# A change to a kernel

A Trainium2 kernel in Tile. Each change is traced through the code before it is run; then its result is given, and at the end why.

## The inputs

From the reference program:

~~~python
D_MODEL = 2048
BATCH = 1
SEQ = 512
DEPTH = 2
PLE_DIM = 256
FOX_HEADS = 16
FOX_HEAD_DIM = 64
FOX_W = FOX_HEADS * FOX_HEAD_DIM
Q_BLOCK = 128
RWKV_HEADS = 16
RWKV_HEAD_SIZE = 64
RWKV_W = RWKV_HEADS * RWKV_HEAD_SIZE
RWKV_DECAY_LORA = 64
RWKV_ICLR_LORA = 64
RWKV_SHIFT_COLS = 3 * RWKV_W + RWKV_DECAY_LORA + RWKV_ICLR_LORA
AB_COLS = 4 * FOX_W + FOX_HEADS + RWKV_SHIFT_COLS + RWKV_W
AB_OUT = FOX_W + RWKV_W
GMLP_W = D_MODEL
GMLP_GROUPS = 16
GMLP_GROUP_CH = GMLP_W // GMLP_GROUPS
GMLP_CHUNK = 128
C_COLS = 3 * GMLP_W
N_AB_LAYERS = (DEPTH + 1) // 2
N_C_LAYERS = DEPTH // 2
RMS_EPS = 1e-6
LN_EPS = 1e-5
RWKV_GN_EPS = 64e-5
kernel_name = 'hybrid_fox_rwkv7_gmlp_sandwich_ple'
_drawn_inputs = setup_inputs
def setup_inputs(seed: int = 0) -> dict:
    key = jax.random.key(seed)
    ks = iter(jax.random.split(key, 40))
    nrm = lambda shape, scale: scale * jax.random.normal(next(ks), shape, jnp.float32)
    uni = lambda shape, lo, hi: jax.random.uniform(next(ks), shape, jnp.float32, lo, hi)
    E, C = N_AB_LAYERS, N_C_LAYERS
    return {
        'x': nrm((BATCH, SEQ, D_MODEL), 1.0),
        'p': nrm((DEPTH, BATCH, SEQ, PLE_DIM), 1.0),
        'norm_pre': 1.0 + nrm((DEPTH, D_MODEL), 0.02),
        'norm_post': 1.0 + nrm((DEPTH, D_MODEL), 0.02),
        'ab_w_in': nrm((E, D_MODEL, AB_COLS), D_MODEL ** -0.5),
        'fox_f_bias': uni((E, FOX_HEADS), 1.0, 5.0),
        'rwkv_mu': uni((E, RWKV_SHIFT_COLS), 0.0, 1.0),
        'rwkv_w0': uni((E, RWKV_W), -6.0, 1.0),
        'rwkv_w2': nrm((E, RWKV_DECAY_LORA, RWKV_W), 0.1),
        'rwkv_a0': nrm((E, RWKV_W), 0.1),
        'rwkv_a2': nrm((E, RWKV_ICLR_LORA, RWKV_W), 0.1),
        'rwkv_k_k': 0.85 + nrm((E, RWKV_W), 0.05),
        'rwkv_k_a': 1.0 + nrm((E, RWKV_W), 0.05),
        'rwkv_r_k': nrm((E, RWKV_HEADS, RWKV_HEAD_SIZE), 0.1),
        'rwkv_ln_g': 1.0 + nrm((E, RWKV_W), 0.02),
        'rwkv_ln_b': nrm((E, RWKV_W), 0.02),
        'ab_w_out': nrm((E, AB_OUT, D_MODEL), AB_OUT ** -0.5),
        'c_w_in': nrm((C, D_MODEL, C_COLS), D_MODEL ** -0.5),
        'c_ln_g': 1.0 + nrm((C, GMLP_W), 0.02),
        'c_ln_b': nrm((C, GMLP_W), 0.02),
        'c_w_s': nrm((C, GMLP_GROUPS, GMLP_CHUNK, GMLP_CHUNK), GMLP_CHUNK ** -0.5),
        'c_b_s': 1.0 + nrm((C, GMLP_GROUPS, GMLP_CHUNK), 0.01),
        'c_w_out': nrm((C, GMLP_W, D_MODEL), GMLP_W ** -0.5),
        'ple_w_proj': nrm((DEPTH, PLE_DIM, D_MODEL), PLE_DIM ** -0.5),
        'ple_w_gate': nrm((DEPTH, D_MODEL, D_MODEL), D_MODEL ** -0.5),
    }
def setup_inputs(seed=0):
    import zlib
    import numpy as np
    out = dict(_drawn_inputs(seed))
    spreads = {}
    factors = {'norm_post': 3.005,
     'rwkv_ln_g': 3.903,
     'rwkv_ln_b': 3.858,
     'c_ln_g': 8.0,
     'c_ln_b': 8.0,
     'c_b_s': 8.0}
    for name, (base, spread) in spreads.items():
        noise = np.random.default_rng([zlib.crc32(name.encode()), seed]).standard_normal(out[name].shape)
        drawn = base * np.exp(spread * noise) if base else spread * noise
        out[name] = __import__('jax').numpy.asarray(drawn.astype(out[name].dtype))
    for name, factor in factors.items():
        out[name] = (out[name] * factor).astype(out[name].dtype)
    return out
~~~

## The kernel

This version passes the check below. Parts that the changes do not touch are left out, as marked.

~~~python
import math
from collections import deque
from contextlib import ExitStack, nullcontext
import concourse.bass as bass
import concourse.tile as tile
from concourse import mybir
from concourse.masks import make_identity
F32 = mybir.dt.float32
F32R = mybir.dt.float32r
AF = mybir.ActivationFunctionType
ALU = mybir.AluOpType
AX = mybir.AxisListType
PSUM = bass.MemoryType.PSUM
P = 128
T = 512
D = 2048
KT = D // P
HP = 100000
GC = 4
# ... lines 20 to 24 left out
LNSET = "natural_log_exp_and_others"
# ... lines 26 to 32 left out
even = lambda n, first, last: [WIN * (first + (last - first) * k / (n - 1)) for k in range(n)]
# ... lines 34 to 44 left out
BLOCKS = [slice(n, n + 32) for n in range(0, P, 32)]
WPRI = HP + HP // 2
# ... lines 47 to 49 left out
BUFS = {
    "r": 2, "k": 2, "v": 3, "rkb": 3, "Pd": 1, "PC": 3, "GR": 4, "AM": 1, "BKt": 2, "SV": 2,
    "UV": 2, "pp": 1, "g": 1, "Bs": 2, "AT": 1, "X": 1, "M": 1, "R": 1, "T": 1, "Yt": 2, "tm0": 1, "tm1": 1,
}
def f(ap):
    return ap.bitcast(F32)
FIRST = lambda a, b, end=(3, 4, 7): [
    (b, 1, False), (a, 1, True), (b, 2, True), (a, 2, True),
# ... lines 58 to 63 stand in the diff
        self.E, self.H, self.acc, self.R, self.done = {}, {}, {}, {}, set()
class Net:
    def __init__(self, tc, ins, out):
        self.tc = tc
        self.nc = tc.nc
        self.i = ins
        self.out = out
        self.n = 0
        self.ntm = 0
    def nm(self, s):
        self.n += 1
        return f"{s}_{self.n}"
    def t(self, pool, shape, tag, dt=F32, bufs=None):
        if bufs is None:
            bufs = BUFS.get(tag)
        if bufs is None:
            return pool.tile(shape, dt, tag=tag, name=self.nm(tag))
        return pool.tile(shape, dt, tag=tag, name=self.nm(tag), bufs=bufs)
# ... lines 82 to 84 left out
    def constants(self, cp, sp):
        nc, i = self.nc, self.i
        self.ident = self.t(cp, [P, P], "ident")
        make_identity(nc, self.ident)
        self.ones = self.t(cp, [P, P], "ones")
        nc.vector.memset(self.ones, 1.0)
        self.epsc = self.t(cp, [P, 4], "epsc")
        for j, v in enumerate((RMS_EPS, LN_EPS, GN_EPS, 1.0)):
# ... lines 93 to 113 left out
    def column_rows(self, n, cp, ps, tag, turn=lambda eng, op, *args: op(*args)):
        nc = self.nc
        grp, rows, st = self.grp
        pt = self.t(ps, [P, 512], tag)
# ... lines 118 to 149 left out
    def dense_fm(self, wap, c0, xhi, xlo, ps, kts=None):
        nc = self.nc
        nk = len(xhi)
        acc = self.t(ps, [P, T], "mm")
        for k, hi, lo in self.stream(wap, c0, P, kts or list(range(nk)), None):
# ... lines 155 to 175 left out
    def dense_tm(self, wap, c0, n, xhi, xlo, ps, tag="mm", pre=None, behind=1):
# ... lines 177 to 179 left out
        for k, hi, lo in self.led(self.stream(wap, c0, n, list(range(nk)), None), nk, pre):
# ... lines 181 to 183 left out
            for m in range(4):
                for j, hi, lo in rows:
                    xh = xhi[j][:, m * P : (m + 1) * P]
                    xl = xlo[j][:, m * P : (m + 1) * P]
# ... lines 188 to 216 left out
        for tl in self.AR + self.Tfin:
# ... lines 218 to 221 left out
        for tl, base in ((strict, -1), (incl, 0), (small, -1)):
# ... lines 223 to 253 left out
    def parts(self, src, pool, tag):
        nc = self.nc
        hi = self.t(pool, [P, T], tag + "h", F32R)
        lo = self.t(pool, [P, T], tag + "l", F32R)
# ... lines 258 to 262 left out
        acc = self.t(ps, [P, T], "pp")
        for j, part in enumerate(parts):
# ... lines 265 to 275 left out
    def lora_mm(self, q, ps, tag="pp"):
        nc = self.nc
        acc = self.t(ps, [P, T], tag)
# ... lines 279 to 281 left out
    def ln_exp(self, x, src, pre, post, after=None):
# ... lines 283 to 296 left out
        nc.scalar.activation(out, acc, AF.Copy, scale=om)
# ... lines 298 to 300 left out
    def rwkv_prep(self, pr, st, wp, ps):
# ... lines 302 to 307 left out
        sg = self.t(wp, [P, T], "sg")
        nc.scalar.activation(sg, pz, AF.Sigmoid, bias=col("rwkv_w0"))
# ... lines 310 to 312 left out
        last = nc.scalar.activation(a, pa, AF.Sigmoid, bias=col("rwkv_a0"))
# ... lines 314 to 320 left out
        sq = self.t(wp, [P, T], "gn")
        nc.scalar.activation(sq, kk, AF.Square)
        yield
        sq = self.parts(sq, wp, "bs")
# ... lines 325 to 355 left out
    def rwkv_ops(self, st, h, wp):
# ... lines 357 to 363 left out
        parts = [slice(0, 64), slice(64, 128)]
# ... lines 365 to 378 left out
    def rwkv_head(self, st, h, wp, ps):
# ... lines 380 to 385 left out
        AT, A32, off, flip = (x[:, h * GC : h * GC + GC] for x in st["hd"])
# ... lines 387 to 409 left out
    def rwkv_tokens(self, st, h, wp, ps):
# ... lines 411 to 423 left out
        SV = self.t(wp, [P, GC, 2, 64], "SV")
# ... lines 425 to 428 left out
        sv = SV.rearrange("p (m a) q i -> p m a q i", a=2)
        for a, src in enumerate((slice(0, 64), slice(64, 128))):
# ... lines 431 to 436 left out
    def rwkv_inverse(self, st, wp, ps):
# ... lines 438 to 454 left out
        for b in (2, 8):
# ... lines 456 to 470 left out
            W = self.t(wp, shape, "M")
# ... lines 472 to 497 left out
    def rwkv_chain(self, st, h, wp, ps):
# ... lines 499 to 503 left out
        for e in range(GC):
            cc = h * GC + e
            SV = SVg[:, e]
# ... lines 507 to 536 left out
    def rwkv_fin(self, pr, st, wp, ps):
# ... lines 538 to 543 left out
        sq = self.t(wp, [P, T], "gn")
        nc.scalar.activation(sq, Yt, AF.Square)
        yield
        sq = self.parts(sq, wp, "bs")
# ... lines 548 to 563 left out
    def rwkv_all(self, dense, first, wp, ps):
# ... lines 565 to 575 left out
        def ahead():
# ... lines 577 to 583 left out
        ops = lambda pr, h: self.rwkv_ops(sts[pr], h, wp)
# ... lines 585 to 590 left out
        lead, at = [], 0.5
# ... lines 592 to 599 left out
        for _ in range(EARLY[0]):
            ahead()
        todo = []
        def put(pr, n, step):
            todo.append((1 + 2 * WIN * pr + n, step))
        def run(pr, make, *args_places):
            *args, places = args_places
            gen = []
            def step():
# ... lines 609 to 619 left out
        for pr in range(8):
# ... lines 621 to 639 left out
        for pr, n in enumerate(BESIDE):
# ... lines 641 to 646 left out
        for _ in range(EARLY[1]):
            ahead()
        self.weave([])
    def fox_setup(self, W, xhi, xlo, cp, wp, ps):
        nc, i = self.nc, self.i
        H = 16
        raw = self.t(self.wraw, [P, 1024], "raw")[:, : KT * H].rearrange("p (k c) -> p k c", c=H)
        nc.sync.dma_start(raw, W[:, C_FA : C_FA + H].rearrange("(k p) c -> p k c", p=P))
        parts = []
# ... lines 656 to 663 left out
        acc = self.t(ps, [P, T], "mm")
# ... lines 665 to 677 left out
        nc.scalar.activation(e, e, AF.Exp, scale=-1.0)
# ... lines 679 to 686 left out
        pt = self.t(ps, [P, 4, H], self.tm())
# ... lines 688 to 694 left out
    def fox_load(self, pr, cols, dense, wp, ps):
        nc = self.nc
        aq, ak, av = [lambda c=c: dense(c) for c in cols]
        place = lambda j: self.slot("yh", (1 - pr % 2) * 8 + j)
        Q, KH, KL, V = ([place(2 * j + q) for q in range(2)] for j in range(4))
        halves = [slice(0, 64), slice(64, 128)]
        acc = ak()
        for q, own in enumerate(halves):
# ... lines 703 to 706 left out
        acc = aq()
        for q, own in enumerate(halves):
# ... lines 709 to 725 left out
    def fox_pair(self, pr, ld, y, scale, wp, ps):
        ld, tokens = ld
        GAP, FS, FT, FV, FW = (n * scale for n in FOX)
        side = [(FW, tokens)]
        for q, head in enumerate(zip(*ld)):
            st = {}
            for b in range(4):
                n = 4 * q + b
                at = GAP * n + (1.5 if pr == 0 else 0)
# ... lines 735 to 738 left out
    def fox_scores(self, h, b, st, head, wp, ps):
        nc = self.nc
        Q, KH, KL, _ = head
# ... lines 742 to 745 left out
        W = (b + 1) * P
# ... lines 747 to 751 left out
        first = ExitStack()
# ... lines 753 to 770 left out
    def fox_probs(self, b, st, wp, ps):
        nc = self.nc
        s, W = st["s", b], (b + 1) * P
        pt = self.t(ps, [P, T], self.tm())
        for m in range(b + 1):
            nc.tensor.transpose(pt[:, m * P : (m + 1) * P], s[:, m * P : (m + 1) * P], self.ident)
        p4 = pt[:, :W].rearrange("p (m t) -> p m t", t=P)
        hi, lo = (x[:, 0 : b + 1, b, :] for x in st["PT"])
        with self.tc.high_priority(SPRI):
            nc.scalar.copy(hi, p4)
            nc.vector.tensor_tensor(lo, p4, f(hi), ALU.subtract)
    def fox_values(self, q, st, head, y, ps):
        nc = self.nc
        own, oth = (slice(x * 64, x * 64 + 64) for x in (q, 1 - q))
# ... lines 785 to 792 left out
        nc.scalar.copy(y[own], po[oth])
        nc.vector.tensor_tensor(y[own], y[own], po[own], ALU.add)
    def row_rstd(self, acc, dst, after):
        n = acc.shape[0]
        self.ln_exp(dst, acc, dict(bias=self.epsc[0:n, 0:1], scale=1.0 / D), -0.5, after)
    def ple_x(self, layer, dp, ps):
        nc = self.nc
        pt_in = self.t(self.wraw, [P, 1024], "raw").rearrange("p (m c) -> p m c", c=256)
        nc.sync.dma_start(pt_in, self.i["p"][layer, 0].rearrange("(m p) c -> p m c", p=P))
        his, los = [], []
        for j in range(2):
# ... lines 804 to 815 stand in the diff
            los.append(lo)
        return his, los
    def slot(self, kind, n, dt=F32R):
        pool = self.xp if kind == "xl" else self.ya
        return self.t(pool, [P, T], f"{kind}{n}", dt)
    def xh(self, n, dt=F32R):
        if n % 4 == 0:
            self.xhb = self.t(self.xp, [P, 4, T], f"xh{n // 4}", dt)
        return self.xhb[:, n % 4, :]
    def x_pair(self, n):
        return self.xh(n), self.slot("xl", n)
    def finish(self, src, hi, lo):
        nc = self.nc
        nc.scalar.copy(hi, src)
        nc.vector.tensor_tensor(lo, src, f(hi), ALU.subtract)
    def gated(self, n, t, wp, tag, place):
        g = self.t(wp, [P, T], tag)
        self.nc.vector.tensor_tensor(g, self.y[n], t, ALU.mult)
        hi, lo = place(n)
        self.finish(g, hi, lo)
        return hi, lo
    def dense_all(self, wap, c0, ops, ps, wide=1, pre=None, kts=None):
        nc = self.nc
        xhi, xlo = ops
        nk = KT if pre is not None else len(xhi)
        for g in range(wide):
            accs = [self.t(ps, [P, T], "mm") for _ in range(4)]
            src = self.stream(wap, c0 + g * T, T, kts or list(range(nk)), None)
            for k, hi, lo in self.led(src, nk, None if g else pre):
# ... lines 845 to 853 left out
    def post_norm(self, wap, gname, ops, keep, ps, wp, early, filler, kts=None, pre=None):
        nc, tc = self.nc, self.tc
        accq = None
        for n, acc in self.dense_all(wap, 0, ops, ps, 3, pre, kts):
            accq = self.add_sq(accq, acc, n, wp)
            last = keep(n, acc, gname[:, n : n + 1])
            early(n)
        next(filler)
        with tc.high_priority(HP):
            pt = self.t(ps, [P, T], "mm")
            nc.tensor.matmul(pt, self.ones, accq, start=True, stop=True)
            self.row_rstd(pt, self.rstdB, last)
        for _ in filler:
            pass
    def run(self):
        tc = self.tc
        with ExitStack() as ctx:
            pool = lambda name, bufs: ctx.enter_context(tc.tile_pool(name=name, bufs=bufs))
            cp, xp = pool("cp", 1), pool("xp", 1)
            self.wraw, self.wsp = pool("wraw", 2), pool("wsp", 4)
            self.xp = xp
            dp = ctx.enter_context(tc.tile_pool(name="dp", bufs=1, space=bass.MemoryType.DRAM))
# ... lines 876 to 890 left out
    def rest(self, cp):
        nc, tc, i = self.nc, self.tc, self.i
        npre, npost = self.cols["norm_pre"], self.cols["norm_post"]
        with ExitStack() as ctx:
# ... lines 895 to 898 left out
            h, xs = [], {}
            with ExitStack() as c2:
                pp = c2.enter_context(tc.tile_pool(name="pp0", bufs=1))
                pj, ops, y2 = [], ([], []), []
                def early(n):
                    if n % 4 == 0:
                        self.hb = self.t(self.xp, [P, 4, T], f"xh{n // 4}")
                    h.append(self.hb[:, n % 4, :])
                    nc.sync.dma_start(h[n], self.xd[:, n, :])
                    if n == 8:
                        self.pops = self.ple_x(0, pp, ps)
                def filler():
                    for n, acc in self.dense_all(i["ple_w_proj"][0], 0, self.pops, ps, 4):
                        pj.append(self.slot("yh", n, F32))
                        nc.scalar.copy(pj[n], acc)
                        if n == 3:
                            yield
                def keep(n, acc, g):
                    y2.append(self.slot("xl", n, F32))
                    return nc.scalar.activation(y2[n], acc, AF.Copy, scale=g)
                def update(n):
# ... lines 920 to 923 left out
                    ops[0].append(hi)
                    ops[1].append(lo)
                self.post_norm(
                    i["ab_w_out"][0], npost[:, 0:16], self.yops, keep, ps, wp, early, filler(), self.ykts
                )
            accq = None
            for n, acc in self.dense_all(i["ple_w_gate"][0], 0, ops, ps, 3, update):
                sg = self.t(wp, [P, T], "sg")
                after = nc.scalar.activation(sg, acc, AF.Sigmoid)
                nc.vector.tensor_tensor(sg, sg, pj[n], ALU.mult)
                nc.vector.tensor_tensor(h[n], h[n], sg, ALU.add)
                accq = self.add_sq(accq, h[n], n, wp)
                nc.sync.dma_start(self.hd[:, n, :], h[n])
                if n % 2:
                    q = n // 2
                    for e in range(2):
                        xs[q, e] = self.slot("yh", 2 * q + e, F32).rearrange("p (a t) -> p a t", a=2)
                        for a in range(2):
                            c = 16 + 2 * q + a
                            nc.scalar.activation(
                                xs[q, e][:, a, :], h[2 * q + a][:, e * 256 : e * 256 + 256],
                                AF.Copy, scale=npre[:, c : c + 1],
                            )
                if n == 8:
                    A11 = self.whole_set()
                    for q in range(4):
                        self.part(A11, q, xs[q, 0])
            wq = self.wq = pool("wq", 1)
# ... lines 952 to 989 stand in the diff
            nc.vector.tensor_tensor(H[q, e], H[q, e], Y[q, e], ALU.add)
        def filler():
            phi, plo = self.pops
            for g in range(4):
                if g == 1:
                    self.A11 = self.whole_set()
                for q in (2 * g - 2, 2 * g - 1) if g else ():
                    update(q, 0)
                    if q < 4:
                        self.part(self.A11, q, H[q, 0])
                accs = self.dense_tm(i["ple_w_proj"][1], g * T, T, phi, plo, ps)
                for m in range(4):
                    pj = self.slot("xl", 4 * (g % 2) + m, F32)
                    nc.scalar.copy(pj, accs[m])
                    nc.scalar.dma_start(self.pd[:, m, g * T : (g + 1) * T], pj)
                if g == 0:
# ... lines 1006 to 1012 stand in the diff
                src = H[2 * g + j // 2, m // 2][:, j % 2, m % 2 * P : m % 2 * P + P]
                nc.tensor.transpose(pt[:, j * P : (j + 1) * P], src, self.ident)
# ... lines 1015 to 1022 stand in the diff
        def late(q):
            update(q, 1)
            update(q + 4, 1)
            s1(q)
        def early_spare():
            for j in range(8):
                spare[j % 2].append(self.slot("yh", j, F32))
        def late_spare():
# ... lines 1031 to 1045 stand in the diff
        def fetch(n, ms):
            for m in ms:
                pj[n, m], res[n, m] = (x[0] for x in spare)
                for x in spare:
                    x.append(x.pop(0))
                nc.sync.dma_start(pj[n, m], self.pd[:, m, n * T : (n + 1) * T])
                nc.sync.dma_start(res[n, m], self.rd[:, m, n * T : (n + 1) * T])
        def emit(pr, m, n, src):
# ... lines 1054 to 1056 left out
            nc.vector.tensor_tensor(o, o, src, ALU.add)
            self.later(
                2, lambda: nc.sync.dma_start(self.out[0, m * P : (m + 1) * P, n * T : (n + 1) * T], o)
            )
        W = i["ple_w_gate"][1]
        pairs = [Pair(W, 2 * j * T, 2 * j, emit) for j in range(2)]
        order = FIRST(*pairs, (4, 7, 3))
        def ahead(step):
            if step + 1 < len(order):
                pr, prod, _ = order[step + 1]
                if prod == 2:
                    fetch(pr.n, (0, 1))
                elif prod == 3:
                    self.later(3, lambda: fetch(pr.n + 1, (0, 1)))
                elif prod == 7:
                    fetch(pr.n + 1, (2, 3))
                    if 4 in pr.done:
# ... lines 1074 to 1130 stand in the diff
        self.homes[id(tl)] = home, tl
        return tl
    def gone(self, tl, first=False):
        home = self.homes.pop(id(tl))[0]
        (self.raws.appendleft if first else self.raws.append)(home)
    def later(self, n, step):
        self.todo.append((self.clock + n, len(self.todo), step))
        self.todo.sort(key=lambda x: x[0])
    def tick(self):
        self.clock += 1
        while self.todo and self.todo[0][0] <= self.clock:
            self.todo.pop(0)[2]()
    def pieces(self, pr, prod, keep):
        nc = self.nc
        block = lambda kh, ch, j: pr.W[
# ... lines 1146 to 1148 left out
        def load(*where):
            tl = self.piece()
            nc.sync.dma_start(view(tl), block(*where))
            return tl
        def grow(tl, *where):
            nc.gpsimd.dma_start(view(tl), block(*where), accum_op=ALU.add)
        def add(tl, other):
            with self.tc.high_priority(self.wpri):
                nc.vector.tensor_tensor(tl, tl, other, ALU.add)
        for j in range(4):
            done = None
            if prod == 1:
# ... lines 1161 to 1163 left out
                else:
                    done = tl
# ... lines 1166 to 1170 left out
            elif prod == 2:
                tl = done = load(1, 0, j)
            elif prod == 6:
                pr.H[j] = load(1, 1, j)
                tl = pr.E[j]
                add(tl, pr.H[j])
            elif prod == 3:
                if j in pr.H:
                    tl = pr.H[j]
                else:
                    tl = done = load(1, 1, j)
            elif prod == 7:
                tl = done = pr.H.pop(j)
                grow(tl, 0, 1, j)
            else:
                tl = done = pr.E.pop(j)
                for a in range(2):
                    g = self.t(self.wq, [P, T], f"half{a}")
                    k = 8 + 2 * j + a
                    nc.sync.dma_start(g, pr.W[k * P : (k + 1) * P, pr.c0 : pr.c0 + T])
                    add(tl[:, a * T : (a + 1) * T], g)
            for a in range(2):
                src = tl[:, a * T : (a + 1) * T]
                hi = self.t(self.wsp, [P, 512], "whi", F32R)
                lo = self.t(self.wsp, [P, 512], "wlo", F32R)
                with self.tc.high_priority(self.wpri):
                    nc.scalar.copy(hi, src)
                    nc.vector.tensor_tensor(lo, src, f(hi), ALU.subtract)
# ... lines 1199 to 1205 stand in the diff
            if first:
                pr.acc[prod] = [self.t(ps, [P, T], "mm") for _ in range(2)]
            acc = pr.acc[{2: 1, 3: 5}.get(prod, prod)]
            hs, ls = sets[prod]
            hold = {1: (6,), 2: (0,)}.get(prod, ())
            if step == len(order) - 1:
                hold = 5, 6
            rows = []
            for k, hi, lo in self.pieces(pr, prod, keep):
# ... lines 1215 to 1227 stand in the diff
                a = acc[m]
                if prod in (1, 5):
                    if m == 0:
                        pr.R[prod] = self.t(self.rp, [P, 2, T], "comb")
                    with tc.high_priority(2 * HP):
                        nc.scalar.copy(pr.R[prod][:, m], a)
                elif prod == 2:
                    pr.emit(pr, m, pr.n, a)
                elif prod == 6:
                    u2 = pr.R[1][:, m]
                    nc.vector.tensor_tensor(u2, a, u2, ALU.add)
                elif prod == 3:
                    nc.vector.scalar_tensor_tensor(a, a, -1.0, pr.R[1][:, m], ALU.mult, ALU.subtract)
                    pr.emit(pr, m, pr.n + 1, a)
            pr.done.add(prod)
            if prod == 7:
                u3 = pr.R[7] = pr.R[1] if 3 in pr.done else self.t(self.rp, [P, 2, T], "comb")
                for m in range(2):
                    nc.vector.tensor_tensor(u3[:, m], acc[m], pr.R[1][:, m], ALU.add)
                    c22 = pr.R[5][:, m]
                    nc.vector.tensor_tensor(c22, c22, u3[:, m], ALU.add)
                    pr.emit(pr, 2 + m, pr.n + 1, c22)
            if prod in (4, 7) and {4, 7} <= pr.done:
                for m in range(2):
                    u = pr.R[7][:, m]
                    nc.vector.tensor_tensor(u, pr.acc[4][m], u, ALU.subtract)
                    pr.emit(pr, 2 + m, pr.n, u)
            after(step)
    def add_sq(self, accq, src, n, wp):
        nc = self.nc
        if accq is None:
            accq = self.t(wp, [P, T], "accq", bufs=1)
            nc.scalar.activation(accq, src, AF.Square)
            return accq
        sq = self.t(wp, [P, T], "sq")
# ... lines 1263 to 1266 left out
    def layer_c(self, cp, sets, accq, after, wp, ps):
        nc, tc, i = self.nc, self.tc, self.i
        W = i["c_w_in"][0]
# ... lines 1270 to 1291 left out
        def mix(g, at):
            gs = slice(g * P, (g + 1) * P)
            fl = lambda x: x.rearrange("p m c -> p (m c)")
            own = {}
            def load():
                par = self.t(wp, [P, T], "accq", bufs=1) if g % 2 else self.rstdB
                own["ws"], own["bc"] = par[:, 0:P], par[:, P : 3 * P].rearrange("p (a c) -> p a c", c=P)
                vn = own["vn"] = self.t(wp, [P, 4, P], "sq")
                nc.scalar.dma_start(vn, self.vd[:, g])
                nc.scalar.dma_start(own["ws"], i["c_w_s"][0, g])
                nc.scalar.dma_start(own["bc"][:, 0, :], i["c_ln_g"][0, gs].partition_broadcast(P))
                nc.scalar.dma_start(own["bc"][:, 1, :], i["c_ln_b"][0, gs].partition_broadcast(P))
            def norm():
                ws, bc, vn = own["ws"], own["bc"], own["vn"]
# ... lines 1306 to 1310 left out
                nc.gpsimd.affine_select(ws, ws, [[-1, P]], ALU.is_ge, 0.0, 0, 1)
                nc.vector.tensor_tensor(vn, vn, row(0), ALU.mult)
                nc.vector.tensor_tensor(vn, vn, row(1), ALU.add)
            def split():
                vn = own["vn"]
                pw = self.t(ps, [P, P], "mm")
                nc.tensor.transpose(pw, own["ws"], self.ident)
                w2 = own["w2"] = self.t(lp, [P, 2, P], "w2", F32R)
                nc.scalar.copy(w2[:, 0], pw)
                nc.vector.tensor_tensor(w2[:, 1], pw, f(w2[:, 0]), ALU.subtract)
                vh, vl = own["v"] = [self.t(wp, [P, 4, P], "sg", F32R) for _ in range(2)]
                nc.scalar.copy(vh, vn)
                nc.vector.tensor_tensor(vl, vn, f(vh), ALU.subtract)
            def mul():
                w2, (vh, vl) = own["w2"], own["v"]
                pm = self.t(ps, [P, 4, P], "mm")
# ... lines 1327 to 1330 left out
                nc.vector.scalar_tensor_tensor(ub, pm, self.bsT[:, g : g + 1], ub, ALU.add, ALU.mult)
            for n, step in ((-11, load), (-4, norm), (0, split), (5, mul)):
                self.later(at + n, step)
        V = [Pair(W, D + 2 * j * T, 2 * j, vals) for j in range(2)]
        U = [Pair(W, 2 * j * T, 2 * j, gates) for j in range(2)]
        G = [Pair(W, 2 * D + 2 * j * T, 2 * j, silu) for j in range(2)]
        order = FIRST(*V)
# ... lines 1338 to 1366 stand in the diff
        def done(step):
            if step == 0:
                pc = self.t(ps, [P, 4, 2], "mm")
                for m in range(4):
                    nc.tensor.matmul(pc[:, m, :], accq[:, m * P : (m + 1) * P], self.ones[:, 0:2], start=True, stop=True)
                self.row_rstd(pc, rc, after)
                bs = self.t(wp, [P, T], "sq")[0:KT, 0:P]
                nc.sync.dma_start(bs, i["c_b_s"][0])
                def turned():
                    pt = self.t(ps, [P, KT], "mm")
                    nc.tensor.transpose(pt, bs, self.ident[0:KT, 0:KT])
                    self.bsT = self.t(lp, [P, KT], "bsT")
                    nc.vector.tensor_copy(self.bsT, pt)
                self.later(12, turned)
            if step == nv - 1:
                for m in range(4):
                    nc.vector.bn_aggr(mv[:, m, :], st[:, m])
                self.ln_exp(rv, mv[:, :, 1], dict(bias=self.epsc[:, 1:2]), -0.5, tables["v"])
                nc.vector.scalar_tensor_tensor(nb, mv[:, :, 0], -1.0, rv, ALU.mult, ALU.mult)
            for j in range(2):
                if step == nv + 14 * j + 1:
                    for e in range(8):
                        mix(8 * j + e, 5 * 8 + 3 + int(6.4 * e))
            if step == nv + 13:
# ... lines 1391 to 1407 stand in the diff
            self.constants(cp, xs)
            first = nc.scalar.preload_act_table_set(LNSET)
        xt = [self.t(xs, [P, D], f"xt{m}", bufs=1) for m in range(4)]
        with tc.high_priority(8 * HP):
            for m in range(3):
                nc.sync.dma_start(xt[m], i["x"][0, m * P : (m + 1) * P, :])
            idle = self.t(ps, [P, T], "pp")
            for _ in range(WARM):
                nc.tensor.matmul(idle[:, :P], self.ones, self.ones, start=True, stop=True)
            self.columns(0, xs)
            nc.sync.dma_start(xt[3], i["x"][0, 3 * P : T, :])
        H = D // 2
        xT = self.t(xs, [P, KT, T], "xT", bufs=1)
        rB = self.t(xs, [P, T], "rB", bufs=1)
        ss, rs = self.t(xs, [P, 4, 2], "ss"), self.t(xs, [P, 4], "rs")
        last = {}
        def turn(eng, op, *args, **kw):
            with ExitStack() as c:
                if eng in last:
                    c.enter_context(tc.issue_after(last[eng].ins))
                last[eng] = op(*args, **kw)
        def squares(m):
            junk = self.t(xs, [P, H], "junk", bufs=1)
            turn("act", nc.scalar.activation, junk, xt[m][:, 0:H], AF.Square, accum_out=ss[:, m, 0:1])
            junk = self.t(xs, [P, H], "junkv", bufs=1)
            turn(
                "dve", nc.vector.tensor_tensor_reduce,
                junk, xt[m][:, H:D], xt[m][:, H:D], 1.0, 0.0, ALU.mult, ALU.add, ss[:, m, 1:2],
# ... lines 1436 to 1446 left out
        def flip(m, qs=range(4)):
# ... lines 1448 to 1456 left out
        pts, diag, pr = {}, [], self.t(ps, [P, T], "pp")
# ... lines 1458 to 1499 left out
        def whole(c0):
# ... lines 1501 to 1507 left out
            def parts(q):
# ... lines 1509 to 1519 left out
        def pre(k):
            xn = self.t(xs, [P, H], ("junk", "junkv")[k % 2], bufs=1)[:, :T]
            scaled = nc.vector.tensor_tensor(xn, xT[:, k, :], rB, ALU.mult)
            hi, lo = self.x_pair(k)
            cast, end = self.split(xn, self.cols["norm_pre"][:, k : k + 1], hi, lo)
            xhi.append(hi)
            xlo.append(lo)
            return scaled, cast, end
        accs = [self.t(ps, [P, T], tag) for tag in ("ch", "ch", "pp")]
        with tc.high_priority(4 * HP):
            xn, cast, _ = pre(0)
# ... lines 1531 to 1537 left out
        for j in range(KT):
            if j + 1 < KT:
                end = pre(j + 1)[-1]
            for q, acc in enumerate(accs):
# ... lines 1542 to 1544 left out
                mm = nc.tensor.matmul(acc, lo, xhi[k], start=False, stop=(k == KT - 1))
# ... lines 1546 to 1557 left out
    def layer_ab(self, cp, pool):
        nc, tc, i = self.nc, self.tc, self.i
        W = i["ab_w_in"][0]
        psA = tc.tile_pool(name="psA", bufs=2, space=PSUM)
        ps = psA.__enter__()
        xhi, xlo = [], []
        dense = lambda c0: self.dense_fm(W, c0, xhi, xlo, ps)
        with ExitStack() as ctx:
            rc = ctx.enter_context(tc.tile_pool(name="rc", bufs=1))
            with tc.tile_pool(name="xs", bufs=2) as xs:
# ... lines 1568 to 1573 left out
            for q, tl in enumerate(self.LOp):
                own, oth = (slice(x * 64, x * 64 + 64) for x in (q, 1 - q))
# ... lines 1576 to 1579 left out
        self.ya = pool("ya", 1)
# ... lines 1581 to 1584 left out
        with tc.tile_pool(name="fc", bufs=1) as fc, tc.tile_pool(name="fw", bufs=2) as fw:
# ... lines 1586 to 1590 left out
            def load(n):
                gz[n] = self.t(fw, [P, T], "gz")
                nc.sync.dma_start(gz[n], self.ahead[C_GATES[n]])
# ... lines 1594 to 1606 left out
            turn = [], [8, 9, 10], [11, 12, 13], [14, 15], [], [3], [4], [5, 6]
# ... lines 1608 to 1635 left out
def kernel(**inputs):
# ... lines 1637 to 1641 left out
    for name in _INS:
        a = _np.ascontiguousarray(inputs[name])
        arrays[f"in_{name}_dram"] = a
        args[name] = nc.dram_tensor(
# ... lines 1646 to 1652 left out
~~~

## The check

Each version is built for the chip and then run in the instruction-level simulator with its race detector on. The run must end, and the outputs must be finite and agree with the reference within bounds. A version can fail by a data race, a semaphore race, a deadlock, NaN or inf, wrong values, a read of memory that it has not written, or a refusal by the build. The simulator fills memory that was never written with NaN and refuses most reads of bytes that still belong to an earlier tile. Tile gives a tile its slot at its first write; tiles of one tag take their slots in the order in which the code first writes them, while other ready work may be reordered; a deadlock over slots is found when the kernel is built. The race detector takes semaphore waits and drains, with what follows from them, as order. Queue order serves between TensorE's matmuls and transposes, except in the row-tile case below; on another engine it does not order a compute instruction's write after an earlier compute instruction's read, whatever the distance. It also counts as data races, when nothing orders them, two engines on one PSUM bank and 32-partition quadrant, reads included; two matmuls from different row tiles of one tiling mode into one bank and quadrant; and two Pool instructions in which different Q7 cores both read or both write the same 16 partitions, the cores being counted from each operand's start partition. A wait on an engine's compute instruction covers its earlier compute instructions. Most reads of SBUF or PSUM bytes last written under another tensor's name are refused, padding included.

## Change 1, to the kernel above

~~~diff
--- before.py
+++ after.py
@@ -58,6 +58,14 @@
     *[(a, n, True) for n in (5, 6, 3, 4, 7)], *[(b, n, True) for n in (*NEXT[2:4], *end)],
 ]
 NEXT = 1, 2, 5, 6, 3, 4, 7
+SETS = {2: ("yl", 0), 5: ("yl", 8), 6: ("xl", 0), 3: ("xl", 8), 7: ("yh", 0), 4: ("yh", 8)}
+OUTS = {2: ("yh", 0), 5: ("yl", 8), 6: ("yh", 8), 3: None, 7: ("xh", 0), 4: ("yl", 0)}
+class Sets:
+    def __init__(self, s):
+        self.s = s
+    def __getitem__(self, n):
+        x = self.s[n]
+        return x[0] if len(x) == 3 else x
 class Pair:
     def __init__(self, W, c0, n, emit):
         self.W, self.c0, self.n, self.emit = W, c0, n, emit
@@ -804,12 +812,8 @@
             pt = self.t(ps, [P, T], "mm")
             for m in range(4):
                 nc.tensor.transpose(pt[:, m * P : (m + 1) * P], pt_in[:, m, j * P : (j + 1) * P], self.ident)
-            if dp is None:
-                hl = self.t(self.rp, [P, 2, T], "comb", F32R)
-                hi, lo = hl[:, 0], hl[:, 1]
-            else:
-                hi = self.t(dp, [P, T], f"phi{j}", F32R)
-                lo = self.t(dp, [P, T], f"plo{j}", F32R)
+            hi = self.t(dp, [P, T], f"phi{j}", F32R)
+            lo = self.t(dp, [P, T], f"plo{j}", F32R)
             nc.scalar.copy(hi, pt)
             nc.vector.tensor_tensor(lo, pt, f(hi), ALU.subtract)
             his.append(hi)
@@ -952,38 +956,80 @@
             self.raws = deque([(self.wraw, "raw", 2)] * 2 + [(wq, f"rq{j}", 1) for j in range(6)])
             self.rp = pool("rp", 3)
             self.lpool = pool("lp", 1)
-            sets, x2, _, s1, s24, s3 = self.sums(xs, wp)
+            _, sets, x2, s1, s24, s3, x22 = self.sums(xs, wp, SETS)
             for q in range(4):
                 x2(q)
             for q in range(4):
                 s24(q, s1(q))
                 s3(q)
-            sets[1], sets[4] = A11, self.set22(xs, wp, True)
-            pops, pre = self.layer_c(cp, sets, accq, after, wp, ps)
-            self.last_layer(cp, pops, pre, wp, ps)
-    def last_layer(self, cp, yops, pre, wp, ps):
-        nc, i = self.nc, self.i
+            for q in range(4):
+                x22(q, True)
+            sets = sets()
+            sets[1] = A11
+            fs, flip = self.layer_c(cp, sets, accq, after, wp, ps)
+            self.last_layer(cp, fs, flip, wp, ps)
+    def last_layer(self, cp, fs, turn, wp, ps):
+        nc, tc, i = self.nc, self.tc, self.i
         npost = self.cols["norm_post"]
         H, Y = {}, {}
-        place = lambda q, e: self.slot("xl", 8 + 2 * q + e, F32) if q < 4 else self.slot("yh", 2 * q + e - 8, F32)
-        def early(n):
-            if n % 2:
-                q = n // 2
-                if n == 9 or n == 13:
-                    self.hb = self.t(self.xp, [P, 4, T], f"xh{2 + (n > 9)}")
-                for e in range(2):
-                    tl = self.slot("yh", 8 + 2 * q + e, F32) if q < 4 else self.hb[:, 2 * (q % 2) + e, :]
-                    H[q, e] = tl.rearrange("p (a t) -> p a t", a=2)
-                    nc.sync.dma_start(H[q, e], self.hd[:, 2 * q : 2 * q + 2, e * 256 : e * 256 + 256])
-            if n == 8:
-                self.pops = self.ple_x(1, None, ps)
-        def keep(n, acc, g):
-            q, a = n // 2, n % 2
+        s, sets, x2, s1, s24, s3, x22 = self.sums(fs, wp, OUTS)
+        s[1] = self.place(("xl", 8))
+        accq = [self.t(wp, [P, T], "accq", bufs=1), self.rstdB]
+        seen = [False, False]
+        def out_block(pr, m, n, src):
+            e, q = m // 2, 2 * n + m % 2
+            tl = self.slot("yh", 2 * q + e, F32) if q < 4 else self.slot("xl", 2 * q + e, F32)
+            Y[q, e] = tl.rearrange("p (a t) -> p a t", a=2)
+            sv = src.rearrange("p (a t) -> p a t", a=2)
+            for a in range(2):
+                c = 16 + 2 * q + a
+                self.last = nc.scalar.activation(Y[q, e][:, a, :], sv[:, a, :], AF.Copy, scale=npost[:, c : c + 1])
+            if seen[e]:
+                sq = self.t(wp, [P, T], "sq")
+                nc.scalar.activation(sq, src, AF.Square)
+                nc.gpsimd.tensor_tensor(accq[e], accq[e], sq, ALU.add)
+            else:
+                nc.scalar.activation(accq[e], src, AF.Square)
+            seen[e] = True
+        def x4():
+            s[3] = self.place(("xh", 2))
+        def load(q):
+            if q % 2 == 0 and q >= 4:
+                self.hb = self.t(self.xp, [P, 4, T], f"xh{q // 2}")
             for e in range(2):
-                if a == 0:
-                    Y[q, e] = place(q, e).rearrange("p (a t) -> p a t", a=2)
-                last = nc.scalar.activation(Y[q, e][:, a, :], acc[:, e * 256 : e * 256 + 256], AF.Copy, scale=g)
-            return last
+                tl = self.slot("yh", 8 + 2 * q + e, F32) if q < 4 else self.hb[:, 2 * (q % 2) + e, :]
+                H[q, e] = tl.rearrange("p (a t) -> p a t", a=2)
+                nc.sync.dma_start(H[q, e], self.hd[:, 2 * q : 2 * q + 2, e * 256 : e * 256 + 256])
+        def ple():
+            self.pops = [], []
+            for j in range(2):
+                src = self.slot("xl", j, F32).rearrange("p (m c) -> p m c", c=P)
+                nc.sync.dma_start(src, i["p"][1, 0, :, j * P : (j + 1) * P].rearrange("(m p) c -> p m c", p=P))
+                pt = self.t(ps, [P, T], "mm")
+                for m in range(4):
+                    nc.tensor.transpose(pt[:, m * P : (m + 1) * P], src[:, m, :], self.ident)
+                for ops, n in zip(self.pops, (8 + 2 * j, 9 + 2 * j)):
+                    ops.append(self.slot("yl", n))
+                self.finish(pt, self.pops[0][j], self.pops[1][j])
+        for q in range(4):
+            self.put(s[1], q, fs[q, 0])
+        steps = [(2 + q, lambda q=q: turn(q + 4, 0)) for q in range(4)]
+        steps += [(6 + q, lambda q=q: x2(q)) for q in range(4)]
+        steps += [(9 + q, lambda q=q: turn(q + 4, 1)) for q in range(4)]
+        steps += [(13, x4)]
+        steps += [(14 + 2 * q, lambda q=q: s1(q)) for q in range(4)]
+        steps += [(22 + 3 * q, lambda q=q: s24(q)) for q in range(4)]
+        steps += [(35 + 3 * q, lambda q=q: s3(q)) for q in range(4)]
+        steps += [(47 + q, lambda q=q: x22(q)) for q in range(4)]
+        steps += [(88 + 3 * q, lambda q=q: load(q)) for q in range(8)]
+        steps += [(82, ple)]
+        for n, step in steps:
+            self.later(n, step)
+        W = i["c_w_out"][0]
+        live = Sets(s)
+        self.seven(FIRST(*[Pair(W, 2 * j * T, 2 * j, out_block) for j in range(2)]), live, ps, fm=True)
+        self.clock += 100
+        self.tick()
         def update(q, e):
             r = self.rstdB[:, e * 256 : e * 256 + 256].unsqueeze(1).broadcast_to([P, 2, 256])
             nc.vector.tensor_tensor(Y[q, e], Y[q, e], r, ALU.mult)
@@ -1006,7 +1052,19 @@
                     yield
             for q in (6, 7):
                 update(q, 0)
-        self.post_norm(i["c_w_out"][0], npost[:, 16:32], yops, keep, ps, wp, early, filler(), None, pre)
+        more = filler()
+        next(more)
+        with tc.high_priority(HP):
+            pt = self.t(ps, [P, T], "mm")
+            for e in range(2):
+                for a in range(2):
+                    nc.tensor.matmul(
+                        pt[:, e * 256 : e * 256 + 256], self.ones, accq[e][:, a * 256 : a * 256 + 256],
+                        start=(a == 0), stop=(a == 1),
+                    )
+            self.row_rstd(pt, self.rstdB, self.last)
+        for _ in more:
+            pass
         def flip(g, m):
             pt = self.t(ps, [P, T], "mm")
             for j in range(4):
@@ -1015,8 +1073,8 @@
             o = self.slot("xl", g + 4 * m, F32) if m < 2 else self.t(wp, [P, T], ("sg", "sq")[m % 2])
             nc.scalar.copy(o, pt)
             nc.scalar.dma_start(self.rd[:, m, g * T : (g + 1) * T], o)
-        sets, x2, less, s1, s24, s3 = self.sums(H, wp)
-        sets[1] = self.A11
+        s, sets, x2, s1, s24, s3, x22 = self.sums(H, wp, SETS)
+        s[1] = self.A11
         for q in range(4):
             x2(q)
         spare = [[], []]
@@ -1031,15 +1089,13 @@
             for j in range(2):
                 tl = self.t(self.xp, [P, 4, T], f"xh{2 + j}")
                 spare[j][:] = [tl[:, q, :] for q in range(4)]
-        def x22():
-            sets[4] = self.set22(H, wp, False)
         steps = [(1 + k, lambda g=g, m=m: flip(g, m)) for k, (g, m) in enumerate((g, m) for g in (2, 0, 3, 1) for m in (0, 1))]
         steps += [(2 + 4 * q, lambda q=q: late(q)) for q in range(4)]
         steps += [(16, early_spare)]
-        steps += [(19 + 3 * q, lambda q=q: s24(q, less(q))) for q in range(4)]
+        steps += [(19 + 3 * q, lambda q=q: s24(q)) for q in range(4)]
         steps += [(30 + k, lambda g=g, m=m: flip(g, m)) for k, (g, m) in enumerate((g, m) for g in (2, 0, 3, 1) for m in (2, 3))]
         steps += [(38 + q, lambda q=q: s3(q)) for q in range(4)]
-        steps += [(43, x22), (47, late_spare)]
+        steps += [(43 + q, lambda q=q: x22(q)) for q in range(4)] + [(47, late_spare)]
         for n, step in steps:
             self.later(n, step)
         pj, res = {}, {}
@@ -1074,57 +1130,68 @@
                         fetch(pr.n, (2, 3))
                 elif prod == 4 and 7 in pr.done:
                     fetch(pr.n, (2, 3))
-        self.seven(order, sets, ps, ahead)
+        self.seven(order, Sets(s), ps, ahead)
         self.clock += 100
         self.tick()
+    def place(self, where):
+        kind, n = where
+        if kind == "xh":
+            tl = [self.t(self.xp, [P, 4, T], f"xh{n + j}", F32R) for j in range(2)]
+            return [[x[:, q, :].rearrange("p (a t) -> p a t", a=2) for q in range(4)] for x in tl]
+        return [[], []], kind, n
+    def put(self, s, q, src):
+        if len(s) == 3:
+            s, kind, n = s
+            if len(s[0]) == q:
+                for j in range(2):
+                    s[j].append(self.pair(kind, n + 4 * j + q))
+        self.part(s, q, src)
     def whole_set(self):
-        tl = [self.t(self.xp, [P, 4, T], f"xh{j}", F32R) for j in range(2)]
-        return [[x[:, q, :].rearrange("p (a t) -> p a t", a=2) for q in range(4)] for x in tl]
+        return self.place(("xh", 0))
     def part(self, s, q, src):
         self.finish(src, s[0][q], s[1][q])
     def pair(self, k, n):
         return self.slot(k, n).rearrange("p (a t) -> p a t", a=2)
     def tmp(self, wp, tag):
         return self.t(wp, [P, T], tag).rearrange("p (a t) -> p a t", a=2)
-    def sums(self, xs, wp):
-        nc = self.nc
-        new = lambda k, o: [[self.pair(k, o + 4 * e + q) for q in range(4)] for e in range(2)]
-        s = {2: new("yl", 0), 5: new("yl", 8), 6: new("xl", 0), 3: new("xl", 8), 7: [[], []]}
+    def sums(self, xs, wp, s):
+        nc = self.nc
+        s = {n: self.place(w) if w else None for n, w in s.items()}
+        def sums(q, n, first=None):
+            t = first
+            if n == 5:
+                t = self.tmp(wp, "sg")
+                nc.vector.tensor_tensor(t, xs[q, 1], xs[q + 4, 1], ALU.subtract)
+            elif n == 6:
+                t = self.tmp(wp, "sq")
+                nc.vector.scalar_tensor_tensor(t, first, -1.0, xs[q, 0], ALU.mult, ALU.subtract)
+            elif n == 3:
+                t = self.tmp(wp, "sg")
+                nc.vector.scalar_tensor_tensor(t, first, -1.0, xs[q + 4, 0], ALU.mult, ALU.subtract)
+            elif n == 7:
+                t = self.tmp(wp, "sq")
+                nc.vector.tensor_tensor(t, xs[q, 0], xs[q, 1], ALU.add)
+            return t
         def x2(q):
-            self.part(s[2], q, xs[q + 4, 0])
-        def less(q):
-            t = self.tmp(wp, "sg")
-            nc.vector.tensor_tensor(t, xs[q, 1], xs[q + 4, 1], ALU.subtract)
+            self.put(s[2], q, xs[q + 4, 0])
+        def s1(q):
+            t = sums(q, 5)
+            self.put(s[5], q, t)
             return t
-        def s1(q):
-            t = less(q)
-            self.part(s[5], q, t)
-            return t
-        def s24(q, t):
-            u = self.tmp(wp, "sq")
-            nc.vector.scalar_tensor_tensor(u, t, -1.0, xs[q, 0], ALU.mult, ALU.subtract)
-            self.part(s[6], q, u)
-            t = self.tmp(wp, "sg")
-            nc.vector.scalar_tensor_tensor(t, u, -1.0, xs[q + 4, 0], ALU.mult, ALU.subtract)
-            self.part(s[3], q, t)
+        def s24(q, t=None):
+            u = sums(q, 6, sums(q, 5) if t is None else t)
+            self.put(s[6], q, u)
+            self.put(s[3], q, sums(q, 3, u))
         def s3(q):
-            t = self.tmp(wp, "sq")
-            nc.vector.tensor_tensor(t, xs[q, 0], xs[q, 1], ALU.add)
-            for e in range(2):
-                s[7][e].append(self.pair("yh", 2 * q + e))
-            self.part(s[7], q, t)
-        return s, x2, less, s1, s24, s3
-    def set22(self, xs, wp, copy):
-        A22 = [[], []]
-        for q in range(4):
+            self.put(s[7], q, sums(q, 7))
+        def x22(q, copy=False):
             src = xs[q + 4, 1]
             if copy:
                 src = self.tmp(wp, "sg")
-                self.nc.scalar.copy(src, xs[q + 4, 1])
-            for e in range(2):
-                A22[e].append(self.pair("yh", 8 + 2 * q + e))
-            self.part(A22, q, src)
-        return A22
+                nc.scalar.copy(src, xs[q + 4, 1])
+            self.put(s[4], q, src)
+        done = lambda: {n: x[0] if len(x) == 3 else x for n, x in s.items()}
+        return s, done, x2, s1, s24, s3, x22
     def piece(self):
         pool, tag, bufs = home = self.raws.popleft()
         tl = self.t(pool, [P, 1024], tag, bufs=bufs)
@@ -1199,7 +1266,7 @@
                 yield 2 * j + a, hi, lo
             if done is not None:
                 self.gone(done)
-    def seven(self, order, sets, ps, after=lambda n: None):
+    def seven(self, order, sets, ps, after=lambda n: None, fm=False):
         nc, tc = self.nc, self.tc
         for step, (pr, prod, keep) in enumerate(order):
             first = prod not in (2, 3)
@@ -1215,13 +1282,21 @@
                 rows.append((k, hi, lo))
                 if k not in hold:
                     for m in range(2):
-                        ms = slice(m * P, (m + 1) * P)
                         for r, hi, lo in rows:
-                            xh, xl = hs[r // 2][:, r % 2, ms], ls[r // 2][:, r % 2, ms]
+                            xh, xl = hs[r // 2][:, r % 2, :], ls[r // 2][:, r % 2, :]
                             more = dict(skip_group_check=True)
-                            nc.tensor.matmul(acc[m], xh, hi, start=(first and r == 0), stop=False, **more)
-                            nc.tensor.matmul(acc[m], xh, lo, start=False, stop=False, **more)
-                            nc.tensor.matmul(acc[m], xl, hi, start=False, stop=(r == 7), **more)
+                            for a in range(2) if fm else (None,):
+                                if fm:
+                                    o = acc[m][:, a * 256 : a * 256 + 256]
+                                    ws = slice((2 * m + a) * P, (2 * m + a + 1) * P)
+                                    parts = (hi[:, ws], xh), (hi[:, ws], xl), (lo[:, ws], xh)
+                                else:
+                                    o, ms = acc[m], slice(m * P, (m + 1) * P)
+                                    parts = (xh[:, ms], hi), (xh[:, ms], lo), (xl[:, ms], hi)
+                                for j, (x, y) in enumerate(parts):
+                                    nc.tensor.matmul(
+                                        o, x, y, start=(first and r == 0 and j == 0), stop=(r == 7 and j == 2), **more
+                                    )
                     rows = []
                 self.tick()
             for m in range(2):
@@ -1338,29 +1413,24 @@
         for pr in (U[0], G[0], U[1], G[1]):
             order += [(pr, prod, True) for prod in NEXT]
         nv = 14
-        yops = [[None] * KT, [None] * KT]
-        def operands(n, src):
-            pt = self.t(ps, [P, T], "mm")
-            for m in range(4):
-                nc.tensor.transpose(pt[:, m * P : (m + 1) * P], src(m), self.ident)
-            if n in (0,):
-                self.yb = [self.t(self.xp, [P, 4, T], f"xh{e}", F32R) for e in range(2)]
-            if n < 4:
-                hi, lo = (x[:, n, :] for x in self.yb)
-            elif n < 8:
-                hi, lo = self.slot("yl", 4 + n), self.slot("yl", 8 + n)
-            else:
-                hi, lo = self.slot("yl", n - 8), self.slot("xl", n - 8)
-            nc.scalar.copy(hi, pt)
-            nc.vector.tensor_tensor(lo, pt, f(hi), ALU.subtract)
-            yops[0][n], yops[1][n] = hi, lo
-        def early(n, at):
-            own = {}
+        fs = {}
+        def turn(q, e, src=None):
+            src = src or (lambda a, m: u[(2 * q + a) // 4][:, m, (2 * q + a) % 4 * P : (2 * q + a) % 4 * P + P])
+            pt = self.t(ps, [P, 2, 256], "mm")
+            for a in range(2):
+                for m in range(2):
+                    nc.tensor.transpose(pt[:, a, m * P : (m + 1) * P], src(a, 2 * e + m), self.ident)
+            fs[q, e] = self.slot("yl" if q < 4 else "xl", 2 * (q % 4) + e, F32).rearrange("p (a t) -> p a t", a=2)
+            nc.scalar.copy(fs[q, e], pt)
+        def early(q, at):
+            y = {}
             def load():
-                y = own["y"] = self.slot("yl", n, F32).rearrange("p (m c) -> p m c", c=P)
-                nc.sync.dma_start(y, self.yd2[:, n])
+                for a in range(2):
+                    y[a] = self.slot("yl", 8 + 2 * q + a, F32).rearrange("p (m c) -> p m c", c=P)
+                    nc.sync.dma_start(y[a], self.yd2[:, 2 * q + a])
             self.later(at - 8, load)
-            self.later(at, lambda: operands(n, lambda m: own["y"][:, m, :]))
+            for e in range(2):
+                self.later(at + e, lambda e=e: turn(q, e, lambda a, m: y[a][:, m, :]))
         def saved(n):
             for m in range(4):
                 nc.scalar.dma_start(self.yd2[:, 4 * n : 4 * n + 4, m, :], u[n][:, m, :].rearrange("p (g c) -> p g c", c=P))
@@ -1391,17 +1461,12 @@
                 for n in range(2):
                     self.later(4, lambda n=n: saved(n))
             if step == nv + 21:
-                for n in range(8):
-                    early(n, (17, 21, 25, 29, 32, 36, 40, 44)[n])
+                for q in range(4):
+                    early(q, 26 + 5 * q)
         self.seven(order, sets, ps, done)
         self.clock += 100
         self.tick()
-        def pre(k):
-            for n in range(8, 11) if k == 0 else range(10 + k, min(11 + k, KT)):
-                last(n)
-        def last(n):
-            operands(n, lambda m: u[n // 4][:, m, n % 4 * P : n % 4 * P + P])
-        return yops, pre
+        return fs, turn
     def enter(self, W, xhi, xlo, rc, xs, cp, ps):
         nc, tc, i = self.nc, self.tc, self.i
         with tc.high_priority(9 * HP):
~~~

### Trace

1. Hunks in order.
   - `SETS`, `OUTS` and `Sets` map products to slot families, resolved lazily.
   - `ple_x` loses its "comb" branch.
   - `run`/`rest` obtains sets through `sums(xs, wp, SETS)`.
   - `last_layer` replaces `post_norm` with `seven(..., fm=True)`: tags yl, yh, xl, xh, "accq", `rstdB`, "sq", "mm".
   - The norm now uses four matmuls into one "mm" bank.
   - The final stage uses `s` and `Sets(s)`; `x22` is spread over 43 to 46.
   - `place`, `put` and `sums` are rewritten and `set22` is gone.
   - `seven` gains an inner loop over `a` and new start/stop flags.
   - `layer_c` replaces `operands` with `turn`, filling `fs`.

2. Are `place` and `put` consistent? `place(("yh", 0))` returns a 3-tuple and `place(("xh", 0))` a 2-list. `put` with q=0, n=8, kind "xl" appends xl8 (hi) and xl12 (lo); q=3 appends xl11 and xl15. `Sets.__getitem__` strips the tuple. The lists fill in q order, so `len(s[0]) == q` holds at each call. Closed.

3. Does `early` in `layer_c` overwrite live sets? It is registered after step 35, the last pair's product 1. The remaining products are 2, 5, 6, 3, 4, 7 at 8 ticks each, ending at offsets 8, 16, 24, 32, 40, 48. Loads at 18, 23, 28, 33 write yl8 to yl15, which set 5 held until 16. Turns from 26 write yl0 to yl7, which set 2 held until 8. The last turn is at 42, inside 48. Closed by `26 + 5 * q`.

4. Are the sets of `last_layer` ready in time? Products take ticks 1-8 (b1), 9-16 (a1), 17-24 (b2), 25-32 (a2), 33-40 (a5), 41-48 (a6), 49-56 (a3), 57-64 (a4), 65-72 (a7), then b5 73-80, b6 81-88, b3 89-96, b4 97-104, b7 105-112.
   - Set 1 is put before the start.
   - `x2` runs at 6 to 9, after turns at 2 to 5.
   - `s1` runs at 14 to 20, after turns at 9 to 12.
   - `x4` at 13 precedes `s24` at 22 to 31.
   - `s3` at 35 to 44 precedes 65; `x22` at 47 to 50 precedes 57.
   - Set 4 goes to yl0 to yl7, whose `fs[q, e]` was last read by `s3` at 44.
   All are written before their first read.

5. Are the output and prefetch slots free? b2 emits q=4,5 with e=0 into xl8 and xl10; set 1 ended at tick 16. a2 emits q=0,1 into yh0 and yh2; set 2 ended with that product's matmuls. `ple` at 82 takes xl0 and xl1 (last read by 47) and yl8 to yl11 (set 5, ended at 80). `load(0)` at 88 takes yh8 and yh9; the eighth row's matmuls are issued before that `self.tick()`. xh2 is taken at 100 and xh3 at 106, after set 3 ended at 96. No cycle of slots shows here.

6. Are the new operands legal? `nc.gpsimd.tensor_tensor(accq[e], accq[e], sq, ALU.add)` has only SBUF operands. ScalarE reads the PSUM `src` directly. In feature-major mode `hi[:, ws]` is [128,128], stationary, and `xh` is [128,256], moving; `o` is half of a 2 KiB bank. For m=1, a=1, `ws` is 384:512, inside the 512 columns. `out_block` with m=3, n=3 gives e=1, q=7, matching feature blocks 14 and 15. Shapes and indices agree.

7. How do the start flags fall in feature-major mode? `acc[m]` is one [P, 512] fp32 tile, one bank, and now carries two accumulation groups, columns 0:256 (a=0) and 256:512 (a=1). The flag is `start=(first and r == 0 and j == 0)`, inside `for a in range(2)`. Take product 1, m=0. `hold` is (6,), so row 0 is flushed alone:
   - r=0, a=0, j=0: start, clears the bank's bits, writes 0:256 and sets their bits.
   - r=0, a=0, j=1,2: accumulate.
   - r=0, a=1, j=0: start again in the same bank, writes 256:512.
   - r=0, a=1, j=1,2: accumulate.
   - r=1, a=0, j=0: start is False.
   Which bits does r=1, a=0 meet? The Trainium skill's page "PSUM — Partial Sum Buffer" says that a `first_mm` matmul clears the written bits over the whole 2 KiB bank on the quadrants it writes, whatever columns it covers, while the data stays. So the start of a=1 cleared the bits of 0:256, and nothing set them again before r=1.

8. Following that state: r=1, a=0, j=0 finds clear bits and overwrites columns 0:256, so row 0's sum there is lost. Its j=1,2 and rows 2 to 7 accumulate onto the rest. A middle row, r=4, behaves normally in both halves. At r=7, a=0 holds rows 1 to 7 and a=1 holds rows 0 to 7. The same page names this case: two groups open in one bank and quadrant cannot both use `first_mm`, and no error is raised.

9. Does another line close it? `skip_group_check=True` only switches a group check off. TensorE matmuls execute in program order, so scheduling cannot restore the sum within this dependent chain. Products 2 and 3 have `first` False and add onto already damaged accumulators of 1 and 5. Products 5, 6, 4 and 7 have `first` True and repeat the loss. In token-major mode `range(2)` is replaced by `(None,)`, with one group per bank, so the other stages are unaffected. The loss is exclusive to the new call.

10. How large is it? Each of products 1, 5, 6, 4 and 7 loses one of its eight 128-wide K tiles in every even feature block (2q+0). These are full hi·hi terms, not low-order corrections. They enter all four combined output blocks, and the squares in `accq`, then the output through `norm_post` (scaled by 3.005), and the PLE gate.

11. Does the norm's reduction share the fault? For e=0 it issues start then non-start on columns 0:256, finished before e=1 starts. Clearing e=0's bits afterwards loses no data. `accq[1]` is `self.rstdB`, read by matmuls whose result `row_rstd` consumes before writing `rstdB`. The values there stay ordered.

12. Final stage: `s24(q)` recomputes product 5's sum itself when `t` is None. `x22` at 43 to 46 reads H before `late_spare` at 47, and yh8 to yh15 were last read as H by `s3` at 38 to 41. Nothing new arises. Lines left out, such as `ln_exp` and the allocation of `u`, do not bear on step 7.

13. Weighing: slots, timing and operands hold in the printed lines. The second start in a shared bank happens on every schedule and erases a K tile from half the feature blocks, leaving finite but wrong numbers. The forecast is a run that ends cleanly and disagrees with the reference.

Verdict before the run: it gives wrong values (chance of passing: 4 in 100).

### Result

The version deadlocked.

~~~text
DeadlockException: Deadlock detected!
Tile half0_3364_16419 (needed by I-16420, InstDMACopy from kernel.py::1257) is waiting for a slot of tag 'half0' of pool 'wq' (bufs=1); all of that tag's slots are held by half0_3358_16393.
Tile half1_3365_16422 (needed by I-16423, InstDMACopy from kernel.py::1257) is waiting for a slot of tag 'half1' of pool 'wq' (bufs=1); all of that tag's slots are held by half1_3359_16396.
Tile rq2_3402_16603 (needed by I-16604, InstDMACopy from kernel.py::1218) is waiting for a slot of tag 'rq2' of pool 'wq' (bufs=1); all of that tag's slots are held by rq2_3234_15833.
Tile rq3_3407_16626 (needed by I-16627, InstDMACopy from kernel.py::1218) is waiting for a slot of tag 'rq3' of pool 'wq' (bufs=1); all of that tag's slots are held by rq3_3239_15855.
Tile rq4_3412_16649 (needed by I-16650, InstDMACopy from kernel.py::1218) is waiting for a slot of tag 'rq4' of pool 'wq' (bufs=1); all of that tag's slots are held by rq4_3244_15877.
Tile rq5_3417_16672 (needed by I-16673, InstDMACopy from kernel.py::1218) is waiting for a slot of tag 'rq5' of pool 'wq' (bufs=1); all of that tag's slots are held by rq5_3249_15899.
Tile yh4_3153_15624 (needed by I-15626, InstTensorTensor from kernel.py::834) is waiting for a slot of tag 'yh4' of pool 'ya' (bufs=1); all of that tag's slots are held by yh4_3012_14900.
Tile accq_3695_17943 (needed by I-17946, InstDMACopy from kernel.py::1376) is waiting for a slot of tag 'accq' of pool 'wp' (bufs=1); all of that tag's slots are held by accq_3648_17730.
Tile yh5_3165_15648 (needed by I-15650, InstTensorTensor from kernel.py::834) is waiting for a slot of tag 'yh5' of pool 'ya' (bufs=1); all of that tag's slots are held by yh5_3013_14903.
Tile sq_3169_15657 (needed by I-15658, InstTensorScalarPtr from kernel.py::1167) is waiting for a slot of tag 'sq' of pool 'wp' (bufs=2); all of that tag's slots are held by sq_3151_15621, sq_3163_15645.
[cut]
~~~

## Trying a fix

The cut message shows a ring in `rest`. `xs[q, e]` lies in yh`2q+e`, but the new `put` places set 7 in yh`q` and yh`4+q`. For q=0 the subtraction in `finish` needs `yh4_3153` while `yh4_3012`, which is `xs[2, 0]`, lives; q=1 needs `yh5_3165` over `xs[2, 1]`. Their sources `sq_3151` and `sq_3163` fill both sq slots, so `s24(2)` cannot get `sq_3169`, yet it and `s3(2)` must read those inputs. `self.pair(kind, n + 4 * j + q)` set this off. The repair must overwrite only inputs already used: `2 * q + j` for yh, as before; moving `s3` into a later loop leaves the ring, since `s3(2)` needs a third sq. This also keeps `x22` in its own slots. Separately, step 7's second start is mended.

~~~diff
--- before.py
+++ after.py
@@ -1145,5 +1145,5 @@
             if len(s[0]) == q:
                 for j in range(2):
-                    s[j].append(self.pair(kind, n + 4 * j + q))
+                    s[j].append(self.pair(kind, n + (2 * q + j if kind == "yh" else 4 * j + q)))
         self.part(s, q, src)
     def whole_set(self):
@@ -1296,5 +1296,5 @@
                                 for j, (x, y) in enumerate(parts):
                                     nc.tensor.matmul(
-                                        o, x, y, start=(first and r == 0 and j == 0), stop=(r == 7 and j == 2), **more
+                                        o, x, y, start=(first and r == 0 and j == 0 and not a), stop=(r == 7 and j == 2), **more
                                     )
                     rows = []
~~~

Each `s3(q)` and `x22(q)` now overwrites only slots of its own q, whose readers come earlier, so the printed ring is gone. The slot count is unchanged. In `seven`, only a=0 starts a bank; the first a=1 matmul meets cleared bits and overwrites, while token-major calls keep their flag through `None`. The risk is a later deadlock, in `last_layer` or through left-out pool sizes, that the cut message hid. A pass is somewhat likelier than not. Chance of passing: 64 in 100.

The patched version passed the check.

The run confirms that both edits together build and give values within bounds; neither was tested alone, so the need for `and not a` rests on the PSUM rule, and the patched version was not run on a chip. The patch cures the slot fault and gives up no part of the change. "The repair must overwrite only inputs already used" is too strong: another "sq" buffer could also break the ring, if space allowed. The sentence on `s3(q)` and `x22(q)` holds for `rest`, where `x22(q)` overwrites `xs[q + 4, 0]` and `xs[q + 4, 1]`. In `last_layer`, `OUTS` sends set 7 to xh and set 4 to yl, where the edited index changes nothing.

## Why change 1 failed

The rule is the check's own: a tile gets its slot at its first write, and here it waits until the last reader of the slot's previous tile is done. A temporary read by a write that waits keeps its own slot too. Before the change, `self.pair("yh", 2 * q + e)` protected these lines: set 7 overwrote `xs[q, 0]` and `xs[q, 1]`, whose last reader is the sum of that same `s3(q)`.

The second fault follows the Trainium skill's page "PSUM — Partial Sum Buffer": on trn2 a `first_mm` matmul clears the written bits of the whole 2 KiB bank in the quadrants that it writes, so a bank and quadrant shared by two open groups may carry one such start. The removed token-major lines had one group per bank.

On a chip. The build stops while the instructions are being ordered, so no program exists and nothing reaches a chip.

The trace in hindsight. Step 2 computed slots from `n + 4 * j + q` for xl, and checked list lengths, not who held the slots. Steps 4 and 5 tested slots only in `last_layer`. No step visited the loop `s24(q, s1(q))`, `s3(q)` in `rest`, where sources and set 7 share the yh family. Comparing the removed index with the new one, then running q=0 to q=2 against two "sq" buffers, would have shown the cycle. The lines that open `wp` in `rest` are left out, so the count of two comes from the message. Step 13 is false where it says that the slots hold and forecasts a run that ends cleanly.

Steps 7 and 8 describe a second fault by the skill's page on PSUM. It did not run in the failing version, because the build stopped first, and in the patched version each accumulator in `seven` gets at most one start per product, so no run showed its wrong values.

To carry over. When a refactor gives several sets one slot-index formula, compare it with each removed formula, and for every set written over its own sources check that each step takes only slots whose last reader is not a later step needing the same temporaries.
